# Reworked expert gate-weighting loads, skipped-block fallback branch and final output stage of the fused conv/MLA/PEER kernel

A Trainium2 kernel in Tile, reviewed for correctness before it was run.

## The reference

~~~python
import jax, jax.numpy as jnp
from jax import lax
import numpy as np
D_MODEL = 2048
BATCH = 1
SEQ = 256
DEPTH = 1
CHUNK = 64
Q_BLOCK = 128
D_CONV = D_MODEL // 2
CONV_GROUPS = 8
CONV_K = 3
QK_NOPE = 128
QK_ROPE = 64
V_HEAD = 128
MLA_HEADS = (D_MODEL // 2) // V_HEAD
D_ATTN_OUT = MLA_HEADS * V_HEAD
Q_LORA = D_MODEL // 4
KV_LORA = D_MODEL // 4
ROPE_THETA = 10000.0
D_MIX = D_CONV + D_ATTN_OUT
IN_SPLIT_SIZES = (D_CONV, D_CONV, D_CONV, Q_LORA, KV_LORA, QK_ROPE)
IN_COLS = sum(IN_SPLIT_SIZES)
PEER_HEADS = 8
PEER_N_KEYS = 128
PEER_N_EXPERTS = PEER_N_KEYS * PEER_N_KEYS
PEER_QDIM = 256
PEER_TOPK = 16
PEER_TOKEN_BLOCK = 128
N_MOD = 6
EPS = 1e-6
NEG_INF = -1e30
kernel_name = 'hybrid_conv_mla_peer_adaln_block'
def rms_norm(x, g):
    x32 = x.astype(jnp.float32)
    y = x32 * lax.rsqrt(jnp.mean(x32 * x32, axis=-1, keepdims=True) + EPS)
    return (y * g.astype(jnp.float32)).astype(x.dtype)
def group_rms_norm(x, g, n_groups):
    shp = x.shape
    xg = x.reshape(shp[:-1] + (n_groups, shp[-1] // n_groups)).astype(jnp.float32)
    y = xg * lax.rsqrt(jnp.mean(xg * xg, axis=-1, keepdims=True) + EPS)
    return (y.reshape(shp) * g.astype(jnp.float32)).astype(x.dtype)
def rope_tables(seq, dim):
    inv = 1.0 / (ROPE_THETA ** (jnp.arange(0, dim, 2, dtype=jnp.float32) / dim))
    ang = jnp.arange(seq, dtype=jnp.float32)[:, None] * inv[None, :]
    return jnp.cos(ang), jnp.sin(ang)
def apply_rope(x, cos, sin):
    x32 = x.astype(jnp.float32)
    x1, x2 = jnp.split(x32, 2, axis=-1)
    out = jnp.concatenate([x1 * cos - x2 * sin, x2 * cos + x1 * sin], axis=-1)
    return out.astype(x.dtype)
def short_conv_mixer(b_gate, c_gate, h, conv_w):
    z = c_gate * h
    seq = z.shape[1]
    zp = jnp.pad(z, ((0, 0), (CONV_K - 1, 0), (0, 0)))
    y = conv_w[0] * zp[:, 0:seq]
    for k in range(1, CONV_K):
        y = y + conv_w[k] * zp[:, k:k + seq]
    return b_gate * y
def mla_attention(q_lat, kv_lat, k_rope_raw, g_q_lat, w_uq, g_kv_lat, w_ukv):
    bsz, seq, _ = q_lat.shape
    q = (rms_norm(q_lat, g_q_lat) @ w_uq).reshape(bsz, seq, MLA_HEADS, QK_NOPE + QK_ROPE)
    q_nope, q_rope = q[..., :QK_NOPE], q[..., QK_NOPE:]
    kv = (rms_norm(kv_lat, g_kv_lat) @ w_ukv).reshape(bsz, seq, MLA_HEADS, QK_NOPE + V_HEAD)
    k_nope, v = kv[..., :QK_NOPE], kv[..., QK_NOPE:]
    cos, sin = rope_tables(seq, QK_ROPE)
    q_rope = apply_rope(q_rope, cos[None, :, None, :], sin[None, :, None, :])
    k_rope = apply_rope(k_rope_raw, cos[None], sin[None])
    scale = (QK_NOPE + QK_ROPE) ** -0.5
    chunk_id = jnp.arange(seq) // CHUNK
    outs = []
    for blk in range(seq // Q_BLOCK):
        q0, q1 = blk * Q_BLOCK, (blk + 1) * Q_BLOCK
        s = (jnp.einsum('bqhd,bkhd->bhqk', q_nope[:, q0:q1], k_nope[:, :q1])
             + jnp.einsum('bqhr,bkr->bhqk', q_rope[:, q0:q1], k_rope[:, :q1])).astype(jnp.float32) * scale
        mask = chunk_id[None, :q1] <= chunk_id[q0:q1, None]
        s = jnp.where(mask, s, NEG_INF)
        p = jax.nn.softmax(s, axis=-1).astype(v.dtype)
        outs.append(jnp.einsum('bhqk,bkhd->bqhd', p, v[:, :q1]))
    o = jnp.concatenate(outs, axis=1)
    return o.reshape(bsz, seq, D_ATTN_OUT)
def peer_ffn(h, w_q, sub_keys, u_tab, v_tab):
    bsz, seq, d = h.shape
    q = (h @ w_q).reshape(bsz, seq, PEER_HEADS, 2, PEER_QDIM // 2)
    scores = jnp.einsum('bshpd,hpnd->bshpn', q, sub_keys).astype(jnp.float32)
    top_v, top_i = lax.top_k(scores, PEER_TOPK)
    cand = top_v[..., 0, :, None] + top_v[..., 1, None, :]
    cand = cand.reshape(bsz, seq, PEER_HEADS, PEER_TOPK * PEER_TOPK)
    best_v, best_i = lax.top_k(cand, PEER_TOPK)
    i1 = jnp.take_along_axis(top_i[..., 0, :], best_i // PEER_TOPK, axis=-1)
    i2 = jnp.take_along_axis(top_i[..., 1, :], best_i % PEER_TOPK, axis=-1)
    expert = i1 * PEER_N_KEYS + i2
    gate = jax.nn.softmax(best_v, axis=-1).astype(h.dtype)
    n_sel = PEER_HEADS * PEER_TOPK
    n_blk = (bsz * seq) // PEER_TOKEN_BLOCK
    hb = h.reshape(n_blk, PEER_TOKEN_BLOCK, d)
    eb = expert.reshape(n_blk, PEER_TOKEN_BLOCK, n_sel)
    gb = gate.reshape(n_blk, PEER_TOKEN_BLOCK, n_sel)
    def token_block(args):
        hx, ids, g = args
        u = u_tab[ids]
        a = jnp.einsum('td,tnd->tn', hx, u)
        act = jax.nn.gelu(a, approximate=False) * g
        return jnp.einsum('tn,tnd->td', act, v_tab[ids])
    out = lax.map(token_block, (hb, eb, gb))
    return out.reshape(bsz, seq, d)
def setup_inputs(seed: int = 0) -> dict:
    key = jax.random.key(seed)
    ks = jax.random.split(key, 20)
    f32 = jnp.float32
    nrm = lambda k, shape, s: jax.random.normal(k, shape, f32) * s
    gain = lambda k, shape: 1.0 + 0.02 * jax.random.normal(k, shape, f32)
    L = DEPTH
    return {
        'x': jax.random.normal(ks[0], (BATCH, SEQ, D_MODEL), f32),
        'c': jax.random.normal(ks[1], (BATCH, D_MODEL), f32),
        'w_ada': nrm(ks[2], (L, D_MODEL, N_MOD * D_MODEL), 0.5 * D_MODEL ** -0.5),
        'b_ada': nrm(ks[3], (L, N_MOD * D_MODEL), 0.02),
        'g_norm_mix': gain(ks[4], (L, D_MODEL)),
        'w_in': nrm(ks[5], (L, D_MODEL, IN_COLS), D_MODEL ** -0.5),
        'conv_w': nrm(ks[6], (L, CONV_K, D_CONV), CONV_K ** -0.5),
        'g_q_lat': gain(ks[7], (L, Q_LORA)),
        'w_uq': nrm(ks[8], (L, Q_LORA, MLA_HEADS * (QK_NOPE + QK_ROPE)), Q_LORA ** -0.5),
        'g_kv_lat': gain(ks[9], (L, KV_LORA)),
        'w_ukv': nrm(ks[10], (L, KV_LORA, MLA_HEADS * (QK_NOPE + V_HEAD)), KV_LORA ** -0.5),
        'g_out_conv': gain(ks[11], (L, D_CONV)),
        'g_out_attn': gain(ks[12], (L, D_ATTN_OUT)),
        'w_out': nrm(ks[13], (L, D_MIX, D_MODEL), D_MIX ** -0.5),
        'g_norm_ffn': gain(ks[14], (L, D_MODEL)),
        'peer_w_q': nrm(ks[15], (L, D_MODEL, PEER_HEADS * PEER_QDIM), D_MODEL ** -0.5),
        'peer_sub_keys': nrm(ks[16], (L, PEER_HEADS, 2, PEER_N_KEYS, PEER_QDIM // 2), (PEER_QDIM // 2) ** -0.5),
        'peer_u': nrm(ks[17], (L, PEER_N_EXPERTS, D_MODEL), D_MODEL ** -0.5),
        'peer_v': nrm(ks[18], (L, PEER_N_EXPERTS, D_MODEL), PEER_HEADS ** -0.5),
        'g_final': gain(ks[19], (D_MODEL,)),
    }
def reference(x, c, w_ada, b_ada, g_norm_mix, w_in, conv_w, g_q_lat, w_uq, g_kv_lat, w_ukv,
              g_out_conv, g_out_attn, w_out, g_norm_ffn, peer_w_q, peer_sub_keys, peer_u, peer_v, g_final):
    split_at = np.cumsum(IN_SPLIT_SIZES)[:-1].tolist()
    c_act = jax.nn.silu(c)
    for l in range(DEPTH):
        mod = c_act @ w_ada[l] + b_ada[l]
        sh_m, sc_m, gt_m, sh_f, sc_f, gt_f = [m[:, None, :] for m in jnp.split(mod, N_MOD, axis=-1)]
        h = rms_norm(x, g_norm_mix[l]) * (1 + sc_m) + sh_m
        proj = h @ w_in[l]
        b_g, c_g, h_c, q_lat, kv_lat, k_rope_raw = jnp.split(proj, split_at, axis=-1)
        conv_out = short_conv_mixer(b_g, c_g, h_c, conv_w[l])
        attn_out = mla_attention(q_lat, kv_lat, k_rope_raw, g_q_lat[l], w_uq[l],
                                 g_kv_lat[l], w_ukv[l])
        merged = jnp.concatenate([group_rms_norm(conv_out, g_out_conv[l], CONV_GROUPS),
                                  group_rms_norm(attn_out, g_out_attn[l], MLA_HEADS)], axis=-1)
        x = x + gt_m * (merged @ w_out[l])
        h2 = rms_norm(x, g_norm_ffn[l]) * (1 + sc_f) + sh_f
        x = x + gt_f * peer_ffn(h2, peer_w_q[l], peer_sub_keys[l], peer_u[l], peer_v[l])
    return rms_norm(x, g_final)
_drawn_inputs = setup_inputs
def setup_inputs(seed=0):
    import zlib
    import numpy as np
    out = dict(_drawn_inputs(seed))
    spreads = {}
    factors = {'g_norm_mix': 6.227,
     'g_q_lat': 8.0,
     'g_kv_lat': 8.0,
     'g_out_conv': 53.746,
     'g_out_attn': 21.419,
     'g_norm_ffn': 24.758,
     'g_final': 24.733}
    for name, (base, spread) in spreads.items():
        noise = np.random.default_rng([zlib.crc32(name.encode()), seed]).standard_normal(out[name].shape)
        drawn = base * np.exp(spread * noise) if base else spread * noise
        out[name] = __import__('jax').numpy.asarray(drawn.astype(out[name].dtype))
    for name, factor in factors.items():
        out[name] = (out[name] * factor).astype(out[name].dtype)
    return out
~~~

## The kernel before

This version passed the check below.

Parts that the change does not touch are left out, as marked.

~~~python
from contextlib import ExitStack
import numpy as np
import concourse.bass as bass
import concourse.tile as tile
from concourse import mybir
from concourse._compat import with_exitstack
F32 = mybir.dt.float32
F32R = mybir.dt.float32r
BF = mybir.dt.bfloat16
U32 = mybir.dt.uint32
I32 = mybir.dt.int32
AF = mybir.ActivationFunctionType
ALU = mybir.AluOpType
AX = mybir.AxisListType
PSUM = bass.MemoryType.PSUM
DRAM = bass.MemoryType.DRAM
D = 2048
T = 256
NC_ = D // 128
EPS = 1e-6
NEG = -1e30
HEADS = 8
PHEADS = 8
TOPK = 16
NBLK = 128
UPART = 64
WRAW = 3
ARBUFS = 0
S2BUFS = 7
SIDE = 3.3
HPP = 60
HPU = 100
HPV = 0
T0_TO = 80
T1_FROM = 28
T1_TO = 109
SORT_FROM = 82
SORT_SIDE = 2.2
TAIL = 2
AHEAD = 6
REST_AT = 91
LATE = 6
ADA_STEPS = (3, 3, 2)
ADA_LAST = (0, 1, 1)
PACE = (48 - sum(ADA_LAST)) / 43.0
ADA_PE = (2, 3, 6, 7, 10, 13)
ABLK = 8
TB = 16
VEC = {}
_off = 0
for _n, _w in (("c", 16), ("b_ada", 80), ("g_norm_mix", 16), ("g_norm_ffn", 16), ("conv_w", 24),
               ("g_q_lat", 4), ("g_kv_lat", 4), ("g_out_conv", 8), ("g_out_attn", 8)):
    VEC[_n] = _off
    _off += _w
NVEC = _off
class Halves:
    def __init__(self, parts):
        self.parts = parts
    def __getitem__(self, key):
        return self.parts[key[1] // 8][:, key[1] % 8]
def AGENDA(attend, conv_norm):
    return {
        3: [lambda: attend(0, 0)],
        5: [lambda: attend(1, 0)],
        7: [lambda: attend(1, 2)],
        9: [lambda: attend(0, 4)],
        11: [lambda: attend(1, 4)],
        13: [lambda: attend(1, 6)],
        15: [lambda: conv_norm(0, 4, "cn0")],
        17: [lambda: conv_norm(4, 2, "cn1")],
    }
@with_exitstack
def hybrid_block_kernel(
    ctx: ExitStack,
    tc: tile.TileContext,
    xT: bass.AP,
    vecs: bass.AP,
    w_ada: bass.AP,
    w_ada01: bass.AP,
    w_in: bass.AP,
    w_in0: bass.AP,
# ... lines 82 to 94 left out
):
    nc = tc.nc
    V, S, PE = nc.vector, nc.scalar, nc.tensor
    cst = ctx.enter_context(tc.tile_pool(name="cst", bufs=1))
    wp = ctx.enter_context(tc.tile_pool(name="wp", bufs=2))
    psp = ctx.enter_context(tc.tile_pool(name="psp", bufs=8, space=PSUM))
    drp = ctx.enter_context(tc.tile_pool(name="drp", bufs=1, space=DRAM))
    gd = drp.tile([T // TB, 128, 128, TB], F32, name="gd")
    xd = drp.tile([2, 128, 2048], F32, name="xd")
    actd = drp.tile([NBLK * 128, T], F32, name="actd")
    def ps_tile(name):
        return psp.tile([128, 512], F32, tag="ps", name=name)
    ident = cst.tile([128, 128], F32, name="ident")
    ones = cst.tile([128, 128], F32, name="ones")
    V.memset(ones, 1.0)
    iota = cst.tile([128, 128], F32, name="iota")
    nc.gpsimd.iota(iota, pattern=[[1, 128]], base=0, channel_multiplier=0,
                   allow_small_or_imprecise_dtypes=True)
    pidx = cst.tile([128, 1], F32, name="pidx")
    nc.gpsimd.iota(pidx, pattern=[[0, 1]], base=0, channel_multiplier=1,
                   allow_small_or_imprecise_dtypes=True)
    modc = cst.tile([128, 5, 16], F32, name="modc")
    cact = cst.tile([128, 16], F32, name="cact")
    def load_raw(src, name):
        raw = wp.tile([128, 2048], F32, tag="wraw", name=name, bufs=WRAW)
        nc.sync.dma_start(raw, src)
        return raw
    def load_split(src, name, hp=HPP, alloc=None):
        raw = load_raw(src, "r" + name)
        with tc.high_priority(offset=hp):
            if alloc is not None:
                hi, lo = alloc("h" + name), alloc("l" + name)
            else:
                hi = wp.tile([128, 2048], F32R, tag="whi", name="h" + name)
                lo = wp.tile([128, 2048], F32R, tag="wlo", name="l" + name)
            S.activation(hi, raw, AF.Copy)
            V.tensor_tensor(lo, raw, hi.bitcast(F32), ALU.subtract)
        return hi, lo
    def split_to(src, hi, lo):
        S.activation(hi, src, AF.Copy)
        V.tensor_tensor(lo, src, hi.bitcast(F32), ALU.subtract)
    def mm3(dst, w, rhs, ncx, woff=0, sets=None):
        whi, wlo = w
# ... lines 138 to 147 left out
    def rstd_of(pool, tag, ss, n, shape, name, bufs):
        def mk(k):
            return pool.tile(shape, F32, tag=tag, name=f"{name}{k}", bufs=bufs)
# ... lines 151 to 159 left out
    def ada_acc(acc, m, k, pool=None):
        if pool is None:
            raw = load_raw(w_ada[m - 2, k], f"ada{m}_{k}")
        else:
            raw = pool.tile([128, 2048], F32, tag="ar", name=f"ada{m}_{k}", bufs=ARBUFS)
            nc.sync.dma_start(raw, w_ada[m - 2, k])
        if k == 0:
            V.tensor_scalar(acc, raw, cact[:, 0:1], None, ALU.mult)
        else:
            V.scalar_tensor_tensor(acc, raw, cact[:, k:k + 1], acc, ALU.mult, ALU.add)
    with tc.tile_pool(name="pre", bufs=1) as pre:
        def s2(name):
            return pre.tile([128, 512], F32, tag="s2", name=name, bufs=S2BUFS)
        def t8(name, dt=F32, shape=(128, 8, 256)):
            return pre.tile(list(shape), dt, tag="t8", name=name, bufs=6)
        vec = pre.tile([128, NVEC], F32, name="vec")
        nc.sync.dma_start(vec, vecs)
        nc.sync.dma_start(ident, c_mats[:, 0])
        perm = pre.tile([128, 128], F32, name="perm")
        zsel = pre.tile([128, 31], F32, name="zsel")
# ... lines 180 to 184 left out
        xt = pre.tile([128, 16, 256], F32, name="xt")
        for i in range(2):
            nc.sync.dma_start(xt[:, 8 * i:8 * i + 8], xT[:, 8 * i:8 * i + 8])
        rope_t = pre.tile([128, 2, 256], F32, name="rope_t")
        mask_t = pre.tile([128, 2, 512], F32, name="mask_t")
# ... lines 190 to 201 left out
        def tick():
            for gen in list(pending):
                step(gen)
        def drain():
# ... lines 206 to 217 left out
        def ada_cols(m, c0, src):
# ... lines 219 to 222 left out
            if m in (1, 4):
                g = VEC["g_norm_mix" if m == 1 else "g_norm_ffn"] + c0
                V.scalar_tensor_tensor(dst, dst, 1.0, vec[:, g:g + n], ALU.add, ALU.mult)
        def ada_stream(ms):
            for m in ms:
                acc = t8(f"acc{m}", shape=(128, 2048))
                for k in range(16):
                    ada_acc(acc, m, k, pre if ARBUFS else None)
                    if k == 15:
                        spawn(ada_finish(m, acc))
                    yield
        def small(name, n):
            return pre.tile([128, n], F32, tag="sm", name=name, bufs=6)
        def ss_cols(dst, sq, i):
            for tt in range(2):
                PE.matmul(dst[:, 2 * i + tt:2 * i + tt + 1], lhsT=sq[:, tt * 128:(tt + 1) * 128],
                          rhs=ones[:, 0:1], start=True, stop=True)
        def rstd_cols(ps, k, n, nm):
# ... lines 241 to 249 left out
        def rstd_bc(r, cols, nm):
            pb = ps_tile(nm)
            for i, c in enumerate(cols):
                PE.matmul(pb[:, i * 128:(i + 1) * 128], lhsT=r[:, c:c + 1].to_broadcast([128, 128]),
                          rhs=ident, start=True, stop=True)
            return pb
        def big(tag, name, dt=F32R, shape=(128, 16, 256)):
            return cst.tile(list(shape), dt, tag=tag, name=name)
        def shift_split(src, shift, hi, lo):
            S.activation(hi, src, AF.Identity, bias=shift)
            V.scalar_tensor_tensor(lo, src, shift, hi.bitcast(F32), ALU.add, ALU.subtract)
        sacc = s2("sacc")
        for c in range(16):
            sq = s2(f"xsq{c}")
            S.activation(sq[:, :256], xt[:, c], AF.Square)
            if c == 0:
                V.tensor_copy(sacc[:, :256], sq[:, :256])
            else:
                V.tensor_tensor(sacc[:, :256], sacc[:, :256], sq[:, :256], ALU.add)
        pss = ps_tile("xss")
        ss_cols(pss, sacc, 0)
        rb0 = rstd_bc(rstd_cols(pss, 2, D, "n0"), (0, 1), "n0b")
        r0 = pre.tile([128, 256], F32, name="r0")
# ... lines 273 to 275 left out
        def feed(x):
            tick()
            pace[0] += x
            while pace[0] >= 1.0:
                pace[0] -= 1.0
                next(ada, None)
        h = big("T1", "hhi"), big("T2", "hlo")
        NG0 = w_in0.shape[0]
        pin = [ps_tile(f"pin{i}") for i in range(2 * NG0)]
        xsv = {}
        def ada_q(q):
            for m in (1, 0):
                acc = s2(f"acc{m}_{q}")
                prow = ps_tile(f"adarow{m}_{q}")
                for kg in range(4):
                    raw = t8(f"ada{m}_{q}_{kg}", shape=(128, 4, 512))
                    nc.sync.dma_start(raw.rearrange("p a b -> p (a b)"), w_ada01[q, 1 - m, kg])
                    for j in range(4):
# ... lines 294 to 297 left out
                        elif k == 0:
                            V.tensor_scalar(acc, raw[:, j], cact[:, 0:1], None, ALU.mult)
                        else:
                            V.scalar_tensor_tensor(acc, raw[:, j], cact[:, k:k + 1], acc, ALU.mult, ALU.add)
                    if kg < 3:
# ... lines 303 to 308 left out
                if m == 1:
                    xs = s2(f"xs{q}a"), s2(f"xs{q}b")
                    xsv[q] = [x_.rearrange("p (c t) -> p c t", c=2) for x_ in xs]
                    for j in range(4):
                        c = 4 * q + j
# ... lines 314 to 325 left out
        krT = pre.tile([128, 256], F32, name="krT")
        kr2 = pre.tile([128, 2, 256], F32, name="kr2")
        V.memset(kr2, 0.0)
        qrT = pre.tile([128, 4, 256], F32, name="qrT")
        ym = big("T3a", "ym", F32, (128, 8, 256))
        def lat_chain(which, gname):
# ... lines 332 to 334 left out
            for i in range(2):
                S.activation(lsq.rearrange("p (c t) -> p c t", c=2),
                             lat[:, 4 * which + 2 * i:4 * which + 2 * i + 2], AF.Square)
                if i == 0:
                    V.tensor_tensor(acc[:, :256], lsq[:, :256], lsq[:, 256:], ALU.add)
                else:
                    V.tensor_tensor(acc[:, 256:], lsq[:, :256], lsq[:, 256:], ALU.add)
            V.tensor_tensor(acc[:, :256], acc[:, :256], acc[:, 256:], ALU.add)
# ... lines 343 to 346 left out
            yield
            rb = rstd_bc(r, (0, 1), f"rlb{which}")[:, :256]
            for c in range(4):
                i = 4 * which + c
                V.scalar_tensor_tensor(lat[:, i], lat[:, i], vcol(gname, c), rb, ALU.mult, ALU.mult)
            split_to(lat[:, sl], lathi[:, sl], latlo[:, sl])
        def rope(dst, raw, nm, after=None):
# ... lines 354 to 370 left out
        def conv_norm(g0, ng, nm):
            sqs = []
            for i in range(0, ng, 2):
                sq = s2(f"{nm}sq{i}")
                S.activation(sq.rearrange("p (c t) -> p c t", c=2), ym[:, g0 + i:g0 + i + 2], AF.Square)
                sqs.append(sq)
            yield
            sg = ps_tile(nm + "ss")
            for i, sq in zip(range(0, ng, 2), sqs):
                for j in range(2):
                    ss_cols(sg, sq[:, j * 256:(j + 1) * 256], i + j)
            r = rstd_cols(sg, 2 * ng, 128, nm)
            yield
# ... lines 384 to 399 left out
        def conv_group(g, ps=None):
            nt = 3 * g - 3
            cs = s2(f"cs{g}")
            S.activation(cs[:, :256], ps[1] if ps else wtile(nt + 1), AF.Copy)
            ph = ps[2] if ps else wtile(nt + 2)
            z = s2(f"z{g}")
            V.memset(z[:, 0:2], 0.0)
# ... lines 407 to 410 left out
            V.scalar_tensor_tensor(y, z[:, 2:258], vcol("conv_w", 16 + g), y, ALU.mult, ALU.add)
            V.tensor_tensor(y, y, ps[0] if ps else wtile(nt), ALU.mult)
        def uq_tile(j):
            w = load_split(w_uq[j], f"wuq{j}")
            for n2 in range(2):
# ... lines 416 to 420 left out
                if i0 < 8:
                    S.activation(qnT[:, i0:i0 + 2], pv, AF.Copy)
                else:
                    raw = s2(f"qraw{i0}")
                    S.activation(raw, p, AF.Copy)
# ... lines 426 to 438 left out
        def uv_tile(j):
            whi, wlo = load_split(w_ukv[2 + j], f"wuv{j}")
            for tt in range(2):
                p = ps_tile(f"puv{j}_{tt}")
                tsl = slice(tt * 128, (tt + 1) * 128)
                for c in range(4):
                    csl = slice(c * 512, (c + 1) * 512)
                    PE.matmul(p, lhsT=lathi[:, 4 + c, tsl], rhs=whi[:, csl], start=(c == 0), stop=False)
                    PE.matmul(p, lhsT=latlo[:, 4 + c, tsl], rhs=whi[:, csl], start=False, stop=False)
                for c in range(4):
                    csl = slice(c * 512, (c + 1) * 512)
# ... lines 450 to 452 left out
        ATT_SCALE = float(192 ** -0.5)
        def attend(qt, h0):
            nk = qt + 1
            kv = 128 * nk
            G = 4 // nk
# ... lines 458 to 468 left out
            st = pre.tile([128, 3, 4], F32, tag="st", name=nm + "st", bufs=3)
# ... lines 470 to 484 left out
            for g in range(G):
                hh = h0 + g
                for kt in range(nk):
                    i = g * nk + kt
                    PE.matmul(po[:, g * 128:(g + 1) * 128], lhsT=ptT[:, i * 128:(i + 1) * 128],
                              rhs=vt[:, kt, hh * 128:(hh + 1) * 128], start=(kt == 0), stop=(kt == nk - 1))
            on = s2(nm + "on")
            sso = small(nm + "sso", 8)
            for g in range(G):
                gs_ = slice(g * 128, (g + 1) * 128)
                S.activation(on[:, gs_], po[:, gs_], AF.Square, scale=st[:, 2, g:g + 1],
                             accum_out=sso[:, g:g + 1])
            r = rstd_cols(sso, G, 128, nm)
            V.tensor_tensor(r, r, st[:, 2, :G], ALU.mult)
            for g in range(G):
                gs_ = slice(g * 128, (g + 1) * 128)
                V.tensor_scalar(on[:, gs_], po[:, gs_], r[:, g:g + 1], None, ALU.mult)
            yield
            yield
# ... lines 504 to 517 left out
        def after_in0(g):
            tick()
            if g < 2:
# ... lines 521 to 523 left out
                spawn(lat_chain(g, ("g_q_lat", "g_kv_lat")[g]))
            else:
                kraw = s2("kraw")
                S.activation(kraw[:, :256], pin_nt(8), AF.Copy)
# ... lines 528 to 530 left out
        for q in range(4):
            nxt = ada_q(q + 1) if q < 3 else ada
            ws0 = {}
            for g in range(NG0):
                for gg_ in range(g, min(NG0, g + (2 if q == 3 else 1))):
                    if gg_ not in ws0:
                        ws0[gg_] = load_split(w_in0[gg_, q], f"win0_{gg_}_{q}")
# ... lines 538 to 542 left out
                for n in range(4):
                    dst = pin[2 * g + n // 2][:, (n % 2) * 256:(n % 2) * 256 + 256]
                    for j in range(4):
                        c = 4 * q + j
                        sl = slice((4 * n + j) * 128, (4 * n + j + 1) * 128)
                        PE.matmul(dst, lhsT=whi[:, sl], rhs=h[0][:, c],
                                  start=(c == 0 and n % 2 == 0), stop=False, skip_group_check=True)
                        PE.matmul(dst, lhsT=whi[:, sl], rhs=h[1][:, c], start=False, stop=False,
                                  skip_group_check=True)
# ... lines 552 to 556 left out
                if q == 3:
                    after_in0(g)
                for _ in range((ADA_STEPS if q < 3 else ADA_LAST)[g]):
                    next(nxt, None)
            if q == 0:
# ... lines 562 to 569 left out
        vt = pre.tile([128, 2, 1024], F32, tag="t8", name="vt", bufs=6)
# ... lines 571 to 582 left out
        sets = ((0, 1, 2, 3, 8, 9, 10, 11, 12, 13, 14, 15, 4, 5), (6, 7))
        xs1 = big("T2", "xs1", F32)
        sacc1 = s2("sacc1")
        def wout_evict(dt, p):
            V.scalar_tensor_tensor(xt[:, dt], p, modc[:, 2, dt:dt + 1], xt[:, dt], ALU.mult, ALU.add)
            sq = s2(f"x1sq{dt}")
            S.activation(sq[:, :256], xt[:, dt], AF.Square)
            if dt == 0:
                V.tensor_copy(sacc1[:, :256], sq[:, :256])
            else:
                V.tensor_tensor(sacc1[:, :256], sacc1[:, :256], sq[:, :256], ALU.add)
        def wout_scale(dt):
            S.activation(xs1[:, dt], xt[:, dt], AF.Copy, scale=modc[:, 4, dt:dt + 1])
        ws = [load_split(w_out[dt], f"wout{dt}") for dt in range(2)]
        pw = [ps_tile(f"pwout{dt}") for dt in range(2)]
        for k in range(2):
            for c in sets[k]:
                sl = slice(c * 128, (c + 1) * 128)
                for dt in range(2):
                    for i in range(2):
                        PE.matmul(pw[dt][:, :256], lhsT=ws[dt][0][:, sl], rhs=mgs[c // 8][i][:, c % 8],
                                  start=(k == 0 and c == sets[0][0] and i == 0), stop=False)
            if k == 0:
                tick()
            for dt in range(2):
                for c in sets[k]:
                    PE.matmul(pw[dt][:, :256], lhsT=ws[dt][1][:, c * 128:(c + 1) * 128], rhs=mgs[c // 8][0][:, c % 8],
                              start=False, stop=(k == 1 and c == sets[1][-1]))
            if k == 0:
                drain()
# ... lines 613 to 634 left out
        for tt in range(2):
            x1 = t8(f"x1_{tt}", shape=(128, 2048))
            for d4 in range(4):
                p = ps_tile(f"x1p{tt}_{d4}")
                for j in range(4):
                    PE.transpose(p[:, j * 128:(j + 1) * 128],
                                 xt[:, 4 * d4 + j, tt * 128:(tt + 1) * 128], ident)
                S.activation(x1[:, d4 * 512:(d4 + 1) * 512], p, AF.Copy)
            S.dma_start(xd[tt], x1)
    ap_ = ctx.enter_context(tc.tile_pool(name="ap", bufs=1))
    gp = ctx.enter_context(tc.tile_pool(name="gp", bufs=2))
    sp = ctx.enter_context(tc.tile_pool(name="sp", bufs=1))
    def a8(name, shape=(128, 8, 256), dt=F32):
        return ap_.tile(list(shape), dt, tag="A", name=name, bufs=UPART // ABLK)
    def g8(name, shape, dt=F32):
        return gp.tile(list(shape), dt, tag="G", name=name)
    keyT = a8("keyT", (128, 16, 128))
    S.dma_start(keyT, keys)
    qT = [a8(f"qT{i}") for i in range(2)]
    sc = [a8(f"sc{i}", (128, 16, 128)) for i in range(2)]
    tks = a8("tks", (128, 2048))
    svs = [tks[:, i * 256:(i + 1) * 256].rearrange("p (h k) -> p h k", k=16) for i in range(2)]
    sis = [tks[:, 512 + i * 256:768 + i * 256].bitcast(U32).rearrange("p (h k) -> p h k", k=16)
           for i in range(2)]
    sifs = [tks[:, 1024 + i * 256:1280 + i * 256].rearrange("p (h k) -> p h k", k=16) for i in range(2)]
    def m1(name, dt=F32):
        return sp.tile([128, 256], dt, tag="m1", name=name, bufs=5)
    def e2(name):
        return sp.tile([128, 512], F32, tag="e2", name=name, bufs=4)
    def top16(dv, di, s_, tmp):
        V.max(dv[:, 0:8], s_)
        V.max_index(di[:, 0:8], dv[:, 0:8], s_)
        V.match_replace(tmp, dv[:, 0:8], s_, -3.0e38)
        V.max(dv[:, 8:16], tmp)
        V.max_index(di[:, 8:16], dv[:, 8:16], tmp)
    def key_scores(q4):
        for tt in range(2):
# ... lines 672 to 678 left out
    def key_topk(q4):
        for tt in range(2):
            for hp in range(4 * q4, 4 * q4 + 4):
                top16(svs[tt][:, hp], sis[tt][:, hp], sc[tt][:, hp], e2(f"tmp{tt}_{hp}")[:, :128])
    for nt in range(16):
        w = load_split(w_q[nt], f"wq{nt}")
        p = ps_tile(f"pq{nt}")
        mm3(p[:, :256], w, h2, 16)
        S.activation(qT[nt // 8][:, nt % 8], p[:, :256], AF.Copy)
        if nt % 4 == 0 and nt:
            key_scores(nt // 4 - 1)
        if nt % 4 == 1 and nt > 1:
            key_topk(nt // 4 - 1)
    i1T, i2T, gT = [m1(n) for n in ("i1T", "i2T", "gT")]
    work = cst.tile([128, 4096], F32, tag="T2", name="work")
    gmax = [work[:, 2048 + 128 * i:2176 + 128 * i] for i in range(2)]
    stages = {}
    def oh_make(tt, q):
        ohs = []
        for j in range(2):
            oh = e2(f"oh{tt}_{q}_{j}").rearrange("p (j a i) -> p j a i", j=2, a=2)
            for jj in range(2):
                t = tt * 128 + q * 4 + 2 * j + jj
# ... lines 702 to 706 left out
    def oh_use(tt, q, ohs):
# ... lines 708 to 718 left out
        if qq == TB // 4 - 1:
            S.dma_start(gd[tt * (128 // TB) + tb], stage)
            if tb == 0:
                V.tensor_reduce(gmax[tt], stage, AX.X, ALU.max)
            else:
                mx = e2(f"mx{tt}_{tb}")[:, :128]
                V.tensor_reduce(mx, stage, AX.X, ALU.max)
                V.tensor_tensor(gmax[tt], gmax[tt], mx, ALU.max)
    def side_steps():
# ... lines 728 to 732 left out
        for tt in range(2):
            V.tensor_copy(sifs[tt], sis[tt])
            tk = sp.tile([128, 2048], F32, tag="tk", name=f"tk{tt}")
# ... lines 736 to 743 left out
            for hh in range(8):
                top16(bv[:, hh], bi[:, hh], cand[:, hh].rearrange("p a b -> p (a b)"),
                      e2(f"tmc{tt}_{hh}")[:, :256])
                yield 1.7
            bs = tk[:, 1024:1152].bitcast(U32).rearrange("p (h k) -> p h k", k=16)
            sel = tk[:, 1152:1536].rearrange("p (s h k) -> p s h k", s=3, k=16)
            for which in range(2):
                if which == 0:
                    V.tensor_single_scalar(bs, bi, 4, ALU.logical_shift_right)
                else:
                    V.tensor_single_scalar(bs, bi, 15, ALU.bitwise_and)
                bf = tk[:, 1536:1664].rearrange("p (h k) -> p h k", k=16)
# ... lines 756 to 792 left out
    def gtf_finish(acc):
        bt = g8("bt", (128, 2048))
        nc.gpsimd.dma_start(bt, b_gtf.partition_broadcast(128))
        for j in range(4):
            p = ps_tile(f"gtfp{j}")
# ... lines 798 to 800 left out
    perm = cst.tile([128, 128], U32, name="perm_idx")
    miss = cst.tile([128, 1], I32, name="miss")
    def sort_steps():
# ... lines 804 to 826 left out
        for c in range(4):
            for k in range(c + 1):
                PE.matmul(pr[:, c * 128:(c + 1) * 128], lhsT=tot[:, k:k + 1].to_broadcast([128, 128]),
                          rhs=tri if k == c else ones, start=False, stop=(c == 3 and k == 3),
                          skip_group_check=True)
        rk = e2("rk")
        V.tensor_tensor(rk, cls.rearrange("p c i -> p (c i)"), pr, ALU.mult)
        rank = work[:, 640:1024].rearrange("p (c i) -> p c i", c=3)
# ... lines 835 to 849 left out
        V.tensor_reduce(lim[:, 3:4], lim[:, 0:3], AX.X, ALU.max)
        V.tensor_single_scalar(lim[:, 3:4], lim[:, 3:4], 0.0, ALU.is_gt)
        V.tensor_copy(miss, lim[:, 3:4])
        yield 5.0
        pi = ps_tile("inv")
        for ch in range(8):
            isl = slice(ch * 16, (ch + 1) * 16)
            oh = a8(f"sl{ch}", (128, 2, 16, 128), BF)
            vals = a8(f"sv{ch}", (128, 16, 2, 128), BF)
            it = iota.unsqueeze(1).to_broadcast([128, 16, 128])
            for i in range(2):
                V.tensor_tensor(oh[:, i], it, plo[:, i, isl].unsqueeze(2).to_broadcast([128, 16, 128]),
                                ALU.is_equal)
                yield 2.4
            V.tensor_scalar(vals[:, :, 0], oh[:, 1], pidx, None, ALU.mult)
            V.tensor_tensor(vals[:, :, 1], oh[:, 1], iota[:, isl].unsqueeze(2).to_broadcast([128, 16, 128]),
                            ALU.mult)
            yield 4.4
            for i in range(16):
                PE.matmul(pi[:, :256], lhsT=oh[:, 0, i], rhs=vals[:, i].rearrange("p a b -> p (a b)"),
                          start=(ch == 0 and i == 0), stop=(ch == 7 and i == 15))
        pf = work[:, 1280:1408]
        V.tensor_copy(pf, pi[:, 0:128])
        V.scalar_tensor_tensor(pf, pi[:, 128:256], 128.0, pf, ALU.mult, ALU.add)
        V.tensor_copy(perm, pf)
        yield 1.0
    side = side_steps()
    budget = 0.0
    def pay(x):
        nonlocal budget
        budget += x
        while budget > 0:
            st = next(side, None)
            if st is None:
                break
            budget -= st
    ab = []
    def weigh(k, n=ABLK):
        gg = g8(f"gg{k}", (128, T // TB, ABLK, TB))
        nc.gpsimd.dma_start(gg, gd[:, :, k * ABLK:(k + 1) * ABLK, :].rearrange("tb p i t -> p tb i t"))
        av = ab[k].rearrange("p i (a t) -> p i a t", t=TB)
        gv = gg.rearrange("p a i t -> p i a t")
        V.tensor_tensor(av[:, :n], av[:, :n], gv[:, :n], ALU.mult)
        put(k, n)
        return av, gv
    def put(k, n):
        nc.gpsimd.dma_start(actd[k * ABLK * 128:(k * ABLK + n) * 128].rearrange("(i p) t -> p i t", p=128), ab[k][:, :n])
    zero = e2("zero")
    V.memset(zero, 0.0)
    S.dma_start(actd[(NBLK - TAIL) * 128:].rearrange("(i p) t -> p i t", p=128),
                zero.rearrange("p (i t) -> p i t", i=TAIL))
    for i1 in range(NBLK):
        if i1 % ABLK == 0:
            ab.append(a8(f"A{i1}"))
        w = load_split(peer_u[i1], f"u{i1}", HPU)
        p = ps_tile(f"pu{i1}")
        mm3(p[:, :256], w, h2, 16)
        S.activation(ab[-1][:, i1 % ABLK], p[:, :256], AF.Gelu)
        if i1 < UPART:
            pay(SIDE)
            continue
        if i1 == UPART:
            for _ in side:
                pass
            gtf = sp.tile([128, 2048], F32, tag="tk", name="gtf")
            gts = gtf_steps(gtf)
            side = sort_steps()
            budget = 0.0
        if i1 % 4 == 0 and (i1 - UPART) // 4 < NBLK // ABLK - 1:
            weigh((i1 - UPART) // 4)
        if i1 == NBLK - TAIL - 1:
            last = weigh(i1 // ABLK, ABLK - TAIL)
        if i1 >= NBLK - TAIL:
            r = i1 % ABLK
            V.tensor_tensor(last[0][:, r], last[0][:, r], last[1][:, r], ALU.mult)
        if i1 >= SORT_FROM:
            pay(SORT_SIDE)
        if i1 % 3 == 2:
            next(gts, None)
        if i1 == NBLK - 10:
            for _ in gts:
                pass
            gtf_finish(gtf)
    for _ in side:
        pass
    v_rows = peer_v.rearrange("b p d -> (b p) d")
    po = [ps_tile(f"po{i}") for i in range(8)]
    def index(b):
        return bass.IndirectOffsetOnAxis(ap=perm[:, b:b + 1], axis=0)
    def v_raw(b, name):
        raw = a8(f"rv{name}", (128, 2048))
        if b >= 0:
            nc.gpsimd.indirect_dma_start(raw, None, v_rows, index(b))
        else:
            nc.sync.dma_start(raw, peer_v[NBLK + b])
        return raw
    turn = [0]
    def hi_lo(name):
        k = turn[0]
        turn[0] += 1
        if k % 4 < 2:
            return [wp.tile([128, 2048], F32R, tag="w" + x, name=f"{x[0]}v{name}") for x in ("hi", "lo")]
        return spare[:, k % 2], cst.tile([128, 2048], F32R, tag="T3" + "ab"[k % 2], name=f"lv{name}")
    def v_block(raw, w, av, mm, tts, start=(), stop=()):
        hi, lo = w
        with tc.high_priority(offset=HPV):
            S.activation(hi, raw, AF.Copy)
            V.tensor_tensor(lo, raw, hi.bitcast(F32), ALU.subtract)
        mh, ml = mm
        cs = slice(tts[0] * 128, (tts[-1] + 1) * 128)
        split_to(av[:, cs], mh[:, cs], ml[:, cs])
        for tt in tts:
            tsl = slice(tt * 128, (tt + 1) * 128)
            for i, (lhs, rhs) in enumerate(((mh, hi), (mh, lo), (ml, hi))):
                for d4 in range(4):
                    PE.matmul(po[tt * 4 + d4], lhsT=lhs[:, tsl], rhs=rhs[:, d4 * 512:(d4 + 1) * 512],
                              start=(tt in start and i == 0), stop=(tt in stop and i == 2))
    units = []
    rest = []
    for b in range(NBLK):
        tts = [b < T0_TO, T1_FROM <= b < T1_TO]
        units.append((b, [tt for tt in range(2) if tts[tt]]))
        rest.append((b, [tt for tt in range(2) if not tts[tt]]))
    both = [u for u in units if len(u[1]) == 2]
    ones_ = [u for u in units if len(u[1]) == 1]
    rest = [u for u in rest if u[1]]
    main = []
    late = ones_[-LATE:]
    ones_ = ones_[:-LATE]
    while both or ones_:
        if both:
            main.append(both.pop(0))
        if ones_:
            main.append(ones_.pop(0))
    main += late
    tails = [v_raw(i - TAIL, f"d{i}") for i in range(TAIL)]
    raws, ms = [], []
    def fetch_raw(n):
        if n < len(main):
            raws.append(v_raw(main[n][0], f"{main[n][0]}"))
    def fetch_m(n):
        if n < len(main):
            if n % 8 == 0:
                ms.append(g8(f"mc{n}", (128, 8, 256)))
            nc.gpsimd.indirect_dma_start(ms[-1][:, n % 8], None, actd[:, :], index(main[n][0]))
    for n in range(AHEAD - TAIL):
        fetch_raw(n)
    for n in range(AHEAD - TAIL):
        fetch_m(n)
    spare = None
    for i in range(TAIL):
        v_block(tails[i], hi_lo(f"d{i}"), ab[-1][:, ABLK - TAIL + i],
                [m1(f"m{x}d{i}", F32R) for x in "hl"], (0, 1), start=(0, 1) if i == 0 else ())
    final = {}
    for n, (b, tts) in enumerate(main):
        for tt in tts:
            final[tt] = n
    spare = cst.tile([128, 2, 2048], F32R, tag="T1", name="hvs")
    gfin = oacc = None
    for n, (b, tts) in enumerate(main):
        for k in ((AHEAD - TAIL + n * 2, AHEAD - TAIL + n * 2 + 1) if n < TAIL else (n + AHEAD,)):
            fetch_raw(k)
            fetch_m(k)
        if n % 4 == 0:
            mm = wp.tile([128, 4, 2, 256], F32R, tag="wraw", name=f"mm{n}", bufs=WRAW)
        v_block(raws[n], hi_lo(f"{b}"), ms[n // 8][:, n % 8], (mm[:, n % 4, 0], mm[:, n % 4, 1]), tts,
                stop=[tt for tt in tts if final[tt] == n])
        if n == REST_AT:
            flag = nc.values_load(miss[0:1, 0:1], min_val=0, max_val=1)
            with tc.If(flag > 0):
                for rb, rtts in rest:
                    xr = wp.tile([128, 2048], F32, tag="wraw", name=f"xr{rb}", bufs=WRAW)
                    xw = cst.tile([128, 2, 2048], F32R, tag="T2", name=f"xw{rb}")
                    xm = e2(f"xm{rb}")
                    xs = [sp.tile([128, 512], F32R, tag="e2", name=f"xs{i}_{rb}", bufs=4) for i in range(2)]
                    nc.gpsimd.indirect_dma_start(xr, None, v_rows, index(rb))
                    nc.gpsimd.indirect_dma_start(xm[:, :256], None, actd[:, :], index(rb))
                    v_block(xr, (xw[:, 0], xw[:, 1]), xm[:, :256], xs, rtts)
            oacc = cst.tile([128, 2, 2048], F32, tag="T2", name="oacc")
            for tt in range(2):
                nc.sync.dma_start(oacc[:, tt], xd[tt])
            gfin = gp.tile([128, 2048], F32, tag="G", name="gfin")
            nc.sync.dma_start(gfin, g_final.partition_broadcast(128))
    def add_up(po, j, tt, name):
        ds_ = slice(j * 512, (j + 1) * 512)
        tmp = e2(name)
        V.tensor_tensor(tmp, po[tt * 4 + j], gtf[:, ds_], ALU.mult)
        V.tensor_tensor(oacc[:, tt, ds_], oacc[:, tt, ds_], tmp, ALU.add)
    for tt in range(2):
        fs = sp.tile([128, 4], F32, tag="fs", name=f"fs{tt}", bufs=2)
        for d4 in range(4):
            add_up(po, d4, tt, f"ev{tt}_{d4}")
            sq = e2(f"fsq{tt}_{d4}")
            S.activation(sq, oacc[:, tt, d4 * 512:(d4 + 1) * 512], AF.Square, accum_out=fs[:, d4:d4 + 1])
        fsum = sp.tile([128, 1], F32, tag="fsum", name=f"fsum{tt}", bufs=2)
        V.tensor_reduce(fsum, fs, AX.X, ALU.add)
        r = rstd_of(sp, "frs", fsum, D, [128, 1], f"fr{tt}", 4)
        for d4 in range(4):
            ds_ = slice(d4 * 512, (d4 + 1) * 512)
            V.tensor_tensor(oacc[:, tt, ds_], oacc[:, tt, ds_], gfin[:, ds_], ALU.mult)
        for hf in range(2):
            hs = slice(hf * 1024, (hf + 1) * 1024)
            if hf:
                S.activation(oacc[:, tt, hs], oacc[:, tt, hs], AF.Copy, scale=r)
            else:
                V.tensor_scalar(oacc[:, tt, hs], oacc[:, tt, hs], r, None, ALU.mult)
            (S if hf else nc.sync).dma_start(out[tt * 128:(tt + 1) * 128, hs], oacc[:, tt, hs])
def _col(a):
    a = np.asarray(a).reshape(-1, 128)
    return np.ascontiguousarray(a.T)
def _lhs_tiles(w):
    k, n = w.shape
    return np.ascontiguousarray(w.reshape(k // 128, 128, n // 128, 128).transpose(2, 1, 0, 3)).reshape(
        n // 128, 128, k)
def _consts():
    f = np.float32
    inv = (f(1.0) / (f(10000.0) ** (np.arange(0, 64, 2, dtype=f) / f(64)))).astype(f)
    ang = (np.arange(T, dtype=f)[:, None] * inv[None, :]).astype(f)
    cos, sin = np.cos(ang).T, np.sin(ang).T
    rope = np.empty((128, 2, T), f)
    rope[:, 0] = np.tile(cos, (4, 1))
    rope[:, 1] = np.concatenate([-sin, sin, -sin, sin], 0)
    mask = np.zeros((128, 2, 512), f)
    q = np.arange(128)
    m0 = np.where((np.arange(128)[None] // 64) <= (q[:, None] // 64), f(0), f(NEG))
    m1 = np.where((np.arange(256)[None] // 64) <= ((q[:, None] + 128) // 64), f(0), f(NEG))
    mask[:, 0] = np.tile(m0, (1, 4))
    mask[:, 1] = np.tile(m1, (1, 2))
    mats = np.zeros((128, 2, 128), f)
    mats[:, 0] = np.eye(128, dtype=f)
    pm = np.zeros((128, 128), f)
    for p in range(128):
        pm[p ^ 32, p] = 1.0
    mats[:, 1] = pm
    return rope, mask, mats
def kernel(**inputs):
# ... lines 1086 to 1125 left out
    for name, arr in named:
        arr = np.ascontiguousarray(arr)
        arrays[f"in_{name}_dram"] = arr
        args.append(nc.dram_tensor(f"in_{name}_dram", arr.shape, _mybir.dt.from_np(arr.dtype),
                                   kind="ExternalInput").ap())
    args.append(nc.dram_tensor("out_0_dram", (T, D), _mybir.dt.from_np(np.dtype("float32")),
# ... lines 1132 to 1137 left out
~~~

## The change

The change moves the gate multiply of each finished group of eight activation blocks from VectorE to GpSimd. It also holds each gate load back until the current block's Gelu is done, so that the loads spread over the second half of the `peer_u` loop. The fallback for skipped blocks moves to the point where the last raw V block has been fetched, and it uses one fixed set of buffers. The last matmuls of each output half run bank by bank so that eviction starts sooner, the residual add goes to GpSimd, and the Square output goes to PSUM instead of a scratch tile.

~~~diff
--- before.py
+++ after.py
@@ -37,10 +37,9 @@
 SORT_FROM = 82
 SORT_SIDE = 2.2
 TAIL = 2
 AHEAD = 6
-REST_AT = 91
-LATE = 6
+LATE = 4
 ADA_STEPS = (3, 3, 2)
 ADA_LAST = (0, 1, 1)
 PACE = (48 - sum(ADA_LAST)) / 43.0
 ADA_PE = (2, 3, 6, 7, 10, 13)
@@ -885,12 +884,13 @@
             budget -= st
     ab = []
     def weigh(k, n=ABLK):
         gg = g8(f"gg{k}", (128, T // TB, ABLK, TB))
+        nc.gpsimd.tensor_copy(gg[0:1, 0, 0, 0:1], ab[-1][0:1, i1 % ABLK, 0:1])
         nc.gpsimd.dma_start(gg, gd[:, :, k * ABLK:(k + 1) * ABLK, :].rearrange("tb p i t -> p tb i t"))
         av = ab[k].rearrange("p i (a t) -> p i a t", t=TB)
         gv = gg.rearrange("p a i t -> p i a t")
-        V.tensor_tensor(av[:, :n], av[:, :n], gv[:, :n], ALU.mult)
+        (V if n < ABLK else nc.gpsimd).tensor_tensor(av[:, :n], av[:, :n], gv[:, :n], ALU.mult)
         put(k, n)
         return av, gv
     def put(k, n):
         nc.gpsimd.dma_start(actd[k * ABLK * 128:(k * ABLK + n) * 128].rearrange("(i p) t -> p i t", p=128), ab[k][:, :n])
@@ -959,12 +959,15 @@
         cs = slice(tts[0] * 128, (tts[-1] + 1) * 128)
         split_to(av[:, cs], mh[:, cs], ml[:, cs])
         for tt in tts:
             tsl = slice(tt * 128, (tt + 1) * 128)
-            for i, (lhs, rhs) in enumerate(((mh, hi), (mh, lo), (ml, hi))):
-                for d4 in range(4):
-                    PE.matmul(po[tt * 4 + d4], lhsT=lhs[:, tsl], rhs=rhs[:, d4 * 512:(d4 + 1) * 512],
-                              start=(tt in start and i == 0), stop=(tt in stop and i == 2))
+            terms = list(enumerate(((mh, hi), (mh, lo), (ml, hi))))
+            order = [(t, d4) for t in terms for d4 in range(4)]
+            if tt in stop:
+                order = [(t, d4) for d4 in range(4) for t in terms]
+            for (i, (lhs, rhs)), d4 in order:
+                PE.matmul(po[tt * 4 + d4], lhsT=lhs[:, tsl], rhs=rhs[:, d4 * 512:(d4 + 1) * 512],
+                          start=(tt in start and i == 0), stop=(tt in stop and i == 2))
     units = []
     rest = []
     for b in range(NBLK):
         tts = [b < T0_TO, T1_FROM <= b < T1_TO]
@@ -1013,35 +1016,34 @@
         if n % 4 == 0:
             mm = wp.tile([128, 4, 2, 256], F32R, tag="wraw", name=f"mm{n}", bufs=WRAW)
         v_block(raws[n], hi_lo(f"{b}"), ms[n // 8][:, n % 8], (mm[:, n % 4, 0], mm[:, n % 4, 1]), tts,
                 stop=[tt for tt in tts if final[tt] == n])
-        if n == REST_AT:
+        if n == len(main) - 1 - AHEAD:
             flag = nc.values_load(miss[0:1, 0:1], min_val=0, max_val=1)
+            xr = a8("xr", (128, 2048))
             with tc.If(flag > 0):
+                xw = cst.tile([128, 2, 2048], F32R, tag="T2", name="xw")
+                xm = e2("xm")
+                xs = [sp.tile([128, 512], F32R, tag="e2", name=f"xs{i}", bufs=4) for i in range(2)]
                 for rb, rtts in rest:
-                    xr = wp.tile([128, 2048], F32, tag="wraw", name=f"xr{rb}", bufs=WRAW)
-                    xw = cst.tile([128, 2, 2048], F32R, tag="T2", name=f"xw{rb}")
-                    xm = e2(f"xm{rb}")
-                    xs = [sp.tile([128, 512], F32R, tag="e2", name=f"xs{i}_{rb}", bufs=4) for i in range(2)]
                     nc.gpsimd.indirect_dma_start(xr, None, v_rows, index(rb))
                     nc.gpsimd.indirect_dma_start(xm[:, :256], None, actd[:, :], index(rb))
                     v_block(xr, (xw[:, 0], xw[:, 1]), xm[:, :256], xs, rtts)
             oacc = cst.tile([128, 2, 2048], F32, tag="T2", name="oacc")
             for tt in range(2):
                 nc.sync.dma_start(oacc[:, tt], xd[tt])
-            gfin = gp.tile([128, 2048], F32, tag="G", name="gfin")
+            gfin = a8("gfin", (128, 2048))
             nc.sync.dma_start(gfin, g_final.partition_broadcast(128))
     def add_up(po, j, tt, name):
         ds_ = slice(j * 512, (j + 1) * 512)
         tmp = e2(name)
         V.tensor_tensor(tmp, po[tt * 4 + j], gtf[:, ds_], ALU.mult)
-        V.tensor_tensor(oacc[:, tt, ds_], oacc[:, tt, ds_], tmp, ALU.add)
+        nc.gpsimd.tensor_tensor(oacc[:, tt, ds_], oacc[:, tt, ds_], tmp, ALU.add)
     for tt in range(2):
         fs = sp.tile([128, 4], F32, tag="fs", name=f"fs{tt}", bufs=2)
         for d4 in range(4):
             add_up(po, d4, tt, f"ev{tt}_{d4}")
-            sq = e2(f"fsq{tt}_{d4}")
-            S.activation(sq, oacc[:, tt, d4 * 512:(d4 + 1) * 512], AF.Square, accum_out=fs[:, d4:d4 + 1])
+            S.activation(po[tt * 4 + d4], oacc[:, tt, d4 * 512:(d4 + 1) * 512], AF.Square, accum_out=fs[:, d4:d4 + 1])
         fsum = sp.tile([128, 1], F32, tag="fsum", name=f"fsum{tt}", bufs=2)
         V.tensor_reduce(fsum, fs, AX.X, ALU.add)
         r = rstd_of(sp, "frs", fsum, D, [128, 1], f"fr{tt}", 4)
         for d4 in range(4):
~~~

## The check

The check is the build for the chip, then a run in the instruction-level simulator with its race detector on. The run must end, and the outputs must be finite and agree with the reference within bounds. The ways it can end:

A. it passes
B. a data race: two accesses to the same memory (SBUF, PSUM or DRAM) that nothing orders, a PSUM bank conflict among them
C. a semaphore race: a wait that different increments can meet, or an increment or clear that is not ordered with a wait and can change what the wait sees
D. deadlock or hang: instructions wait on each other for ever, whether the build finds the cycle, the simulator stops, or the run times out
E. NaN or inf turns up in an output or on the way
F. wrong values: finite, but they differ from the reference by more than the check allows
G. a read of memory that was never written or still holds another tile's data, or an access out of bounds
H. the build refuses the kernel: no space, an operand or instruction that the hardware rules do not allow, or a check of the builder such as low-precision accumulation
I. the chip stops the program with an error

## The review, before the run

**1. Slots of tag "A" against the new gate in `weigh` (highest risk).**
`a8` gives tag "A" `bufs=UPART // ABLK`, which is 64 // 8 = 8 slots. Before the `peer_u` loop, `keyT`, two `qT`, two `sc` and `tks` take six. A0 and A8 take the other two, and A16 to A56 take over the six earlier ones. Once A56 has been written, the eight slots hold exactly A0, A8, …, A56. None of these is released before its `weigh` and `put`.

At i1 = 64 the loop runs `ab.append(a8(f"A{i1}"))`, so `ab[-1]` is A64, the ninth live tile. Its first write is the Gelu `S.activation(ab[-1][:, i1 % ABLK], ...)`. That write needs a slot, and only the release of A0 can give the first one.

A0's last accessors are the multiply and the `put` of `weigh(0)`, called a few lines later in the same trip. In the old version `weigh(0)` read only `gd` and A0. It was ready while the Gelu of block 64 waited, so the scheduler could let it go first.

Now `weigh(0)` starts with `nc.gpsimd.tensor_copy(gg[0:1, 0, 0, 0:1], ab[-1][0:1, i1 % ABLK, 0:1])`. With i1 = 64 this reads A64, row 0. The chain is:
- Gelu(64) needs A64's slot, so it waits for A0's release.
- A0's release waits for `put(0)`, which reads the product in A0.
- The product needs `gg`, loaded by the `dma_start` into `gg`.
- That load overlaps the element written by the copy, so it follows the copy.
- The copy reads A64, so it follows Gelu(64).

This is a closed cycle. No other `weigh` can free a slot: `weigh(1)` at i1 = 68 reads A64, row 4, and later ones read A64 or later tiles. Reordering does not help, because every edge is a data or slot dependency. The scheduler should find no ready instruction and report the deadlock at build. From k = 1 on the gate would be harmless, because A72 is not needed until i1 = 72. The tight trip is the first one.

**2. Fallback branch.**
`main` has 109 entries (52 with both halves, 57 with one). The branch now sits at n = 109 − 1 − 6 = 102. With `LATE = 4` the last two-half block is also at index 102, so `final[0] == 102`. Its `stop=True` on banks 0 to 3 therefore precedes the branch's further accumulation into them. `stop` clears nothing, so the sums remain right. A group check could object, but the branch runs only if `miss` is nonzero.
- `xr` is declared outside the `If` and first written inside it. It follows the last raw fetch in tag order, so it has slots to wait for.
- `xm` and two `xs` fit in the four `e2` slots. Reuse over `rest` is ordered by tile dependencies.

**3. Matmul order in `v_block`.**
When `tt in stop`, the loop goes bank by bank. Each bank still gets terms i = 0, 1, 2, with stop on i = 2. Safe.

**4. Final stage.**
- The GpSimd add touches only `oacc` and `tmp`, both in SBUF. VectorE still does the PSUM read.
- Square writes fp32 `[128, 512]` into `po[tt * 4 + d4]`, after VectorE's read of that bank in `add_up`. Tile orders this write after read.
- `gfin` in tag "A" is the same 8 KiB shape and is loaded before use.

**5. Shapes and closure.**
`i1` in `weigh` is the enclosing loop variable, set at call time. Both copy operands are `[1, 1]` fp32. The GpSimd multiply keeps matching `p i a t` views. The last call, at i1 = 125, reads A120 row 5, already written in code order, and its multiply stays on VectorE. Numerics are unchanged.

The place that deserves the least trust is the gating `tensor_copy` in `weigh` at i1 = 64.

A 5, B 1, C 1, D 86, E 0, F 1, G 2, H 4, I 0

Forecast: D.

## The result

The version deadlocked.

~~~text
DeadlockException: Deadlock detected!
Tile A64_10515 (needed by I-10571, InstActivation from kernel.py::907) is waiting for a slot of tag 'A' of pool 'ap' (bufs=8); all of that tag's slots are held by A0_5611, A16_6739, A24_7447, A32_8099, A40_8601, A48_9299, A56_10007, A8_6176.
Tile hu74_11104 (needed by I-11106, InstActivation from kernel.py::129) is waiting for a slot of tag 'whi' of pool 'wp' (bufs=2); all of that tag's slots are held by hu72_10987, hu73_11048.
Tile pu72_10991 (needed by I-10992, InstMatmult from kernel.py::142) is waiting for a slot of tag 'ps' of pool 'psp' (bufs=8); all of that tag's slots are held by pu64_10522, pu65_10584, pu66_10643, pu67_10699, pu68_10755, pu69_10819, pu70_10875, pu71_10931.
Tile ru77_11278 (needed by I-11279, InstDMACopy from kernel.py::119) is waiting for a slot of tag 'wraw' of pool 'wp' (bufs=3); all of that tag's slots are held by ru74_11102, ru75_11161, ru76_11217.
If the tiles on a line above must be live at the same time, raise bufs= for their tag or give some of them another tag.
  line 1135, in kernel: with _tile.TileContext(nc) as tc:
~~~

## The repair

A later version passed the same check. Against the failing version:

~~~diff
--- before.py
+++ after.py
@@ -879,19 +879,19 @@
         budget += x
         while budget > 0:
             st = next(side, None)
             if st is None:
                 break
             budget -= st
     ab = []
     def weigh(k, n=ABLK):
         gg = g8(f"gg{k}", (128, T // TB, ABLK, TB))
-        nc.gpsimd.tensor_copy(gg[0:1, 0, 0, 0:1], ab[-1][0:1, i1 % ABLK, 0:1])
+        nc.gpsimd.tensor_copy(gg[0:1, 0, 0, 0:1], ab[(i1 - 1) // ABLK][0:1, (i1 - 1) % ABLK, 0:1])
         nc.gpsimd.dma_start(gg, gd[:, :, k * ABLK:(k + 1) * ABLK, :].rearrange("tb p i t -> p tb i t"))
         av = ab[k].rearrange("p i (a t) -> p i a t", t=TB)
         gv = gg.rearrange("p a i t -> p i a t")
         (V if n < ABLK else nc.gpsimd).tensor_tensor(av[:, :n], av[:, :n], gv[:, :n], ALU.mult)
         put(k, n)
         return av, gv
     def put(k, n):
         nc.gpsimd.dma_start(actd[k * ABLK * 128:(k * ABLK + n) * 128].rearrange("(i p) t -> p i t", p=128), ab[k][:, :n])
     zero = e2("zero")
~~~

## Why

**The fault.** Two lines close the cycle: the gate at the top of `weigh`, and the point in the trip where `weigh` is called.

`nc.gpsimd.tensor_copy(gg[0:1, 0, 0, 0:1], ab[-1][0:1, i1 % ABLK, 0:1])`

Tag "A" has `bufs=UPART // ABLK`, which is 64 // 8 = 8 slots. By trip i1 = 64 they hold A0, A8, …, A56, and these are exactly the eight holders the message prints. None of them has been through `weigh`, whose first call is in this trip.

**Code order in trip 64.** First `ab.append(a8(f"A{i1}"))` makes A64 the last entry of `ab`. Then `S.activation(ab[-1][:, i1 % ABLK], p[:, :256], AF.Gelu)` writes A64 for the first time, so it is the waiter. Later in the same trip, `weigh(0)` holds the last accesses of A0: its multiply and its `put`. A0 is the holder that should give way. Its last uses come after the waiter in code order, so they must be able to run ahead of it.

In the version before the change they could. `weigh(0)` touched only `gg`, `gd`, A0 and `actd`, so it did not depend on Gelu(64).

After the change they cannot:
- Gelu(64) waits for a slot, the first of which only A0's release would give.
- A0's release waits for `put(0)`, which waits for the multiply, which waits for the load of `gg`.
- That load overwrites the element the copy wrote, so it follows the copy.
- The copy reads A64 row 0, so it follows Gelu(64).

**The other lines of the message** are the backlog behind Gelu(64). The matmuls of blocks 64 to 71 went ahead and hold all eight PSUM slots, pu64 to pu71. So pu72 waits, and hu72 and hu73 stay held. Then hu74 waits, ru74 to ru76 stay unsplit, and ru77 waits. The copy and `put(0)` are not listed because they wait for data, not for a slot.

**Why only the first call.** Counting the tiles of `ab` alone, `weigh(k)` for k up to 14 runs at trip 64 + 4k and frees A(8k), which up to k = 7 makes room for A(64 + 8k) at trip 64 + 8k. Its gate reads block 64 + 4k, which lies in A(64 + 8·(k // 2)). By that count, that tile needs the slot freed by `weigh(k // 2)`. This is the same call only for k = 0.

**The repair.** The one changed line reads `ab[(i1 - 1) // ABLK][0:1, (i1 - 1) % ABLK, 0:1]`. At i1 = 64 that is A56 row 7, written by Gelu(63), and A56 already has its slot. `weigh(0)` can then finish before A64 is written. This cures the cycle and does not merely quiet the tool: the edge from A64 back to A0's release is gone. The gate still spreads the loads, one block earlier.

**Not involved.** The repair keeps the multiply on GpSimd, the moved `tc.If` branch, `LATE = 4`, the bank-by-bank order in `v_block`, the Square into `po` and the GpSimd add. The repaired version passes with all of them.

**Not settled.** The tool prints the slot waits but not the data edges through `gg`; those are read from the code. Raising `bufs` for "A", as the message suggests, should also break the cycle by this reading, but it is not run, and nothing shown says that a ninth slot fits. The gate with the multiply left on VectorE is not run either.

## On a chip

The build raises `DeadlockException` while leaving the `TileContext`, so no program reaches a chip. The cycle is a real one of data and slot dependencies, not a quirk of the checker: with eight slots no order of these instructions satisfies it. This rests on the tool message and the code; no chip run is shown.

## The review in hindsight

The forecast was right, for the right reason. The deciding step was to count the eight "A" slots at i1 = 64, to see that `ab[-1]` is already A64 when `weigh(0)` runs, and to follow `gg` from the copy through the load, the multiply and `put` back to A0's release. It also said why the older version passed: `weigh(0)` could run ahead of the waiting Gelu.

One gap did not change the result. "From k = 1 on the gate would be harmless" is argued only with A72. From `SORT_FROM = 82` on, `sort_steps` also takes tag "A" tiles, `a8(f"sl{ch}", ...)` and `a8(f"sv{ch}", ...)`, and the review did not count them. By trip 80, `weigh(0)` to `weigh(4)` release five slots, while A64, A72 and A80 take three. Two slots are therefore left for the pair of sort tiles. The repaired version, with the gate one block earlier, passes with them.

## What to carry to other kernels

When an instruction is delayed by making it read a newer tile, check whether the delayed work is what frees that tile's slot. Count the slots of the tag at the first trip that exceeds `bufs`, list what must finish before the oldest holder is released, and look for the new tile in that list. A release written after the waiter in code can still serve it, as it did before this change, but not if anything the release waits for depends on the waiter. In this kernel, gating on the previous block, whose tile already has its slot at trip 64, kept a delay without the cycle; in another kernel the same count has to be made again.
